# A change to a kernel

A Trainium2 kernel in raw Bass. Each change is traced through the code before it is run; then its result is given, and at the end why.

## The inputs

From the reference program:

~~~python
D_MODEL = 1024
BATCH = 1
SEQ = 256
DEPTH = 2
D_MIX = D_MODEL
GROUP_W = D_MIX // 4
HEAD_DIM = 64
GLA_HEADS = GROUP_W // HEAD_DIM
GLA_GATE_RANK = 16
GLA_GATE_NORMALIZER = 16.0
GLA_CHUNK = 64
FOX_HEADS = GROUP_W // HEAD_DIM
FOX_BLOCK = 128
SSM_HEADS = GROUP_W // HEAD_DIM
SSM_HEAD_DIM = HEAD_DIM
SSM_GROUPS = 2
SSM_STATE = 128
SSM_CONV = 4
SSM_CHUNK = 128
SSM_XBC = GROUP_W + 2 * SSM_GROUPS * SSM_STATE
SC_GROUPS = 4
SC_CONV = 3
D_FF = 2816
EPS = 1e-6
GLA_COLS = 4 * GROUP_W + GLA_GATE_RANK
FOX_COLS = 3 * GROUP_W + FOX_HEADS
SSM_COLS = GROUP_W + SSM_XBC + SSM_HEADS
SC_COLS = 3 * GROUP_W
IN_COLS = GLA_COLS + FOX_COLS + SSM_COLS + SC_COLS
NSA_HEADS = 8
NSA_KV_HEADS = 2
NSA_GROUP = NSA_HEADS // NSA_KV_HEADS
MOBA_HEADS = 8
MIX_WIDTH = (NSA_HEADS + MOBA_HEADS) * HEAD_DIM
ROT_DIM = HEAD_DIM // 4
ROPE_THETA = 500000.0
CMP_LEN = 32
CMP_STRIDE = 16
CMP_HIDDEN = 256
SLC_BLOCK = 64
SLC_TOPN = 16
WINDOW = 512
MOBA_BLOCK = 256
MOBA_TOPK = 3
def setup_inputs(seed=0):
    out = dict(first_inputs(seed))
    for name, value in second_inputs(seed + 1).items():
        if name != "x":
            out[name + "_2"] = value
    return out
def setup_inputs(seed=0):
    import zlib
    import numpy as np
    out = dict(_drawn_inputs(seed))
    spreads = {}
    factors = {'ffn1_norm': 3.231,
     'gla_b_gate': 3.86,
     'gla_norm': 8.0,
     'fox_b_forget': 2.673,
     'fox_q_norm': 6.02,
     'fox_k_norm': 7.46,
     'fox_out_norm': 4.628,
     'ssm_conv_b': 3.214,
     'ssm_norm': 4.972,
     'sc_out_norm': 5.037,
     'ffn2_norm': 5.89,
     'norm_ffn1_2': 8.0,
     'norm_mix_2': 8.0,
     'pos_ck_2': 8.0,
     'pos_cv_2': 18.985,
     'norm_ffn2_2': 8.0,
     'norm_final_2': 7.847}
    for name, (base, spread) in spreads.items():
        noise = np.random.default_rng([zlib.crc32(name.encode()), seed]).standard_normal(out[name].shape)
        drawn = base * np.exp(spread * noise) if base else spread * noise
        out[name] = jnp.asarray(drawn.astype(out[name].dtype))
    for name, factor in factors.items():
        out[name] = (out[name] * factor).astype(out[name].dtype)
    return out
~~~

## The kernel

This version passes the check below. Parts that the changes do not touch are left out, as marked.

~~~python
from contextlib import ExitStack
import numpy as np
import concourse.bass as bass
from concourse import mybir
F32 = mybir.dt.float32
F32R = mybir.dt.float32r
I32 = mybir.dt.int32
ALU = mybir.AluOpType
ACT = mybir.ActivationFunctionType
AX = mybir.AxisListType.X
P = 128
SEQ, D, FF, DEPTH = 256, 1024, 2816, 2
NT = SEQ // P
KD = D // P
GW, HD, H = 256, 64, 4
EPS = 1e-6
NEG = -1e30
SCALE = HD ** -0.5
SLOT = 1024
RING = 6
AHEAD = 4
STEPS = FF // P
FFN_SLOTS = 3 * STEPS
CHUNKS1 = 30
WO_SLOTS = KD
MIX1 = CHUNKS1 - 1 + WO_SLOTS
STAGES1 = CHUNKS1 + WO_SLOTS
NO_SLOT = 7
CMP_SLOTS = 4
CHUNKS = 31
MIX2 = CHUNKS + WO_SLOTS
LAYER1 = 2 * FFN_SLOTS + MIX1
LAYER2 = 2 * FFN_SLOTS + MIX2
N_SLOTS = DEPTH * (LAYER1 + LAYER2)
NCMP = 15
# ... lines 36 to 42 stand in the diff
    assert c != NO_SLOT
    return c - (c > NO_SLOT)
IP_BANK1 = [6, 5, 4, 7] + [6 - m % 2 for m in range(4, CHUNKS1 // 2)]
SCORED1, TURNED1 = {21: 0, 22: 1}, {22: 0, 23: 1}
AFTER1 = {9: (("gla_z", 0),), 15: (("xsT", 3), ("qk_sums", 4)), 16: (("rowsT", 2),),
          17: (("seg0", 0), ("seg1", 1), ("sc0", 7)), 18: (("fox_rq", 2), ("fox_rk", 3)), 19: (("seg2", 0), ("seg3", 1), ("sc1", 4)),
          21: (("ssd_y", 7),), 22: (("fox_o0", 4),), 23: (("fox_o1", 0), ("ssd_sums", 7)),
          24: (("gla_kd", 1), ("gla_att0", 2), ("gla_att1", 3), ("ssd_r", 7)), 25: (("fox_sums", 4),), 26: (("fox_r", 4),),
          27: (("gla_kv", 7),), 29: (("gla_o", 1),), 30: (("gla_sums", 2),), 31: (("gla_r", 2), ("sc_sums", 3)), 32: (("sc_r", 3),)}
BRANCHES = ("ssd", "fox", "gla", "sc")
GAIN_AT = {"gla": 0, "fox": 2, "ssd": 4, "sc": 6}
KSW, Q0, KVC, GATES, VSW, Q1, M0, MV0, M1, M2, M3, CK, MV1, CV = range(14)
FIRST = {KSW: 0, Q0: 2, KVC: 4, GATES: 6, VSW: 7, Q1: 9, M0: 11, MV0: 13, M1: 15, M2: 17, M3: 19, CK: 21, MV1: 25, CV: 27}
LAST = {m: (FIRST[m + 1] if m < CV else CHUNKS) - 1 for m in FIRST}
OF_CHUNK = {c: m for m in FIRST for c in range(FIRST[m], LAST[m] + 1)}
ENDED = {LAST[m] + 1: m for m in FIRST}
ROPED = [KSW, Q0, Q1, M0, M1, M2, M3]
IP_BANK = {KSW: 6, Q0: 4, KVC: 5, GATES: 6, VSW: 5, Q1: 6, M0: 5, MV0: 6, M1: 5, M2: 6, M3: 5, CK: 6, MV1: 5, CV: 0}
ROPE_AT = {LAST[m] + 1 + (m == KSW): m for m in ROPED}
NEIGHBOURS = [i + 8 if i < 8 else i - 8 if i < 16 else i for i in range(32)]
TAKEN = {6: (KVC,), 7: (Q0,), 8: (GATES,), 9: (VSW,), 11: (Q1,), 15: (MV0,), 27: (MV1,)}
PAIRS = 12
SCORED = {8: 0, 10: 1, 11: 2, 12: 3, 13: 4, 14: 5, 15: 6, 16: 7, 17: 8, 19: 9, 21: 10, 25: 11}
TURNED = {c + (5 if p == 10 else 2): p for c, p in SCORED.items()}
WEIGHED = {c + {9: 4, 10: 2, 11: 3}.get(p, 1): p for c, p in TURNED.items()}
HID0_TURNED, KC_DONE, CMP_SCORED, CMP_BACK, CMP_TURNED = 25, 27, 29, 30, 32
HID1_TURNED, VC_DONE, CMP_WEIGHED = CHUNKS, CHUNKS + 1, CHUNKS + 2
SKIPS = {MIX1: (8, 13, 18, 27, 31), MIX2: (4, 13, 19)}
# ... lines 71 to 96 left out
        self.of, self.count, self.fulls = {}, [0] * 8, [0] * 8
    def add(self, name, bank, by_slot=None, times=1):
        self.of[name] = (bank, self.count[bank], self.fulls[bank], by_slot)
# ... lines 100 to 109 left out
    for T in range(NT):
        for half in range(2):
# ... lines 112 to 114 left out
    for T in range(NT):
        for half in range(2):
# ... lines 117 to 202 left out
def build(nc, x_d, xt_d, w_d, gain_d, last_gain_d, par1_d, par2_d, con_d, out_d):
    with ExitStack() as ctx:
        def sb(name, shape, dt=F32):
            return ctx.enter_context(nc.sbuf_tensor(name, shape, dt))
        def sem(name):
            return ctx.enter_context(nc.semaphore(name))
        raw = sb("raw", [P, RING, SLOT])
        whi = sb("whi", [P, RING, SLOT], F32R)
        wlo = sb("wlo", [P, RING, SLOT], F32R)
        x = sb("x", [P, NT, D])
        xs = sb("xs", [P, NT, D])
# ... lines 214 to 227 left out
        stat = sb("stat", [P, 256])
# ... lines 229 to 241 left out
            pass
        def carve(fields):
            part, at = {}, 0
            for name, width in fields:
                if isinstance(width, str):
                    part[name] = part[width]
                else:
                    part[name] = at
                    at += width
            assert at <= MIX_W, at
            return part
        M1_ = carve([
            ("xbcs", 6 * SEQ), ("siluz", 512), ("silug", 512), ("lrT", SEQ), ("rows", 6 * SEQ), ("rsp", SEQ),
            ("FR", SEQ), ("FL", SEQ), ("DL", SEQ), ("DR", SEQ), ("gq", 512), ("gk", 512), ("gates", 3 * 512), ("eb", 512), ("enb", 512),
            ("fqk", 1024), ("fsq", 1024), ("fT", 1024), ("bv", 512), ("xd", 512), ("av", "xd"), ("avs", "lrT"),
            ("Lm", 1536), ("Mt", 1536), ("P", "Lm"), ("pt", "Mt"), ("kdT", "xbcs"), ("attT", "fqk"), ("states", "rows"), ("Y", "gates"),
            ("sq", "fsq"), ("dc", "fT"), ("dy", "Lm"),
            ("dt", 8), ("nm", 8), ("rowsum", 8), ("rl", 8), ("rf", 16), ("ralogx", 1)])
        M2_ = carve([
            ("kx", 1024), ("blk", 960), ("kr", 512), ("qraw", 1024), ("qr", 1024), ("mr", 2048),
            ("vsw", 512), ("mv", 1024), ("gate", 64), ("hidT", 512), ("hid", 128),
            ("hu", 128), ("hk", 64), ("hv", 128), ("hvr", 256), ("kc", 32), ("vcd", 512), ("cs", 256), ("cpT", 256),
            ("P", 2304), ("pt", 1536), ("nm", 8), ("rowsum", 8), ("fac", 8),
            ("cmx", 16), ("cfac", 16)])
        def m1(name, width):
            return mix[:, M1_[name]:M1_[name] + width]
        def m2(name, width):
            return mix[:, M2_[name]:M2_[name] + width]
# ... lines 270 to 275 stand in the diff
        hi_done = sem("hi_done")
        split_done = sem("split_done")
        slot_used = sem("slot_used")
        bank_full = [sem(f"bank_full{b}") for b in range(8)]
        bank_read = [sem(f"bank_read{b}") for b in range(8)]
        sq_done = sem("sq_done")
        ones_set = sem("ones_set")
        thi_done = sem("thi_done")
        lower_done, summed, rooted_done = sem("lower_done"), sem("summed"), sem("rooted_done")
        sg_done = sem("sg_done")
        hf_done = sem("hf_done")
        hhi_done = sem("hhi_done")
        act_own, dve_own = sem("act_own"), sem("dve_own")
        sm_max = sem("sm_max")
        events = {}
        def ev(name):
            if name not in events:
                events[name] = sem(name)
            return events[name]
        def wait_full(eng, L, name):
            b, _, _, by_slot = L.turns.of[name]
            if by_slot is None:
                eng.wait_ge(bank_full[b], L.fulls(name) + 1)
            else:
                eng.wait_ge(slot_used, L.slot0 + (by_slot + 1 + RING))
        def wait_drained(eng, L, name):
            b, k = L.bank(name)
            eng.wait_ge(bank_read[b], k + 2)
# ... lines 304 to 324 left out
        def split_columns(L, n):
            gated = L.blk and 0 <= n - L.gated < 3
            return slice(0, len(GATED_KS[n - L.gated]) * GATED if gated else SLOT)
# ... lines 328 to 354 left out
            if m in (Q0, Q1):
                c = (m == Q1) * 512
                return m2("qr", 1024)[:, c:c + 512]
            c = [M0, M1, M2, M3].index(m) * 512
            return m2("mr", 2048)[:, c:c + 512]
        y_sum = xs[:].rearrange("p t n -> p (t n)")[:, 0:1024]
        last_gain = mix[:, SPARE:SPARE + D]
        layers = [Layer(l, blk) for blk in range(2) for l in range(DEPTH)]
        behind = dict(zip(range(len(layers)), layers[1:]))
        block = ctx.enter_context(nc.Block())
        @block.sync
        def _(sp):
            def snap(value):
                return value if isinstance(value, int) else sp.snap(value)
            def load(L, n, i=0):
                place, uses = L.raw_use(n)
                slot = snap(L.slot0 + n + RING * i)
                last = L.before(n)
                if last in L.whole:
                    free = snap(L.slot0 + (last + 1 + RING))
                    sp.wait_ge(slot_used, free)
                else:
                    free = snap(L.splits(last) + RING * i)
                    sp.wait_ge(split_done, free)
                sp.dma_start(raw[:, place, :], w_d[bass.ds(slot, 1)].rearrange("a p n -> (a p) n")).then_inc(s_raw[place], 16)
            def layer(l, blk):
                L = Layer(l, blk)
# ... lines 382 to 388 stand in the diff
                        if n == 2:
                            for T in range(NT):
                                sp.dma_start(x[:, T, :], x_d[:, T, :]).then_inc(s_x[T], 16)
                with sp.Fori(0, FFN_SLOTS // RING - begun) as i:
                    for n in range(RING):
                        load(L, n, i + begun)
                row = snap(l + 0)
                done = snap(L.slot0 + RING)
                sp.wait_ge(slot_used, done)
                src, width = (par2_d, PAR2_W) if blk else (par1_d, PAR1_W)
                sp.dma_start(par[:, 0:width], src[bass.ds(row, 1)].rearrange("a p n -> (a p) n")).then_inc(s_par, 16)
                for n in range(FFN_SLOTS, FFN_SLOTS + mixer):
                    load(L, n)
                with sp.Fori(0, FFN_SLOTS // RING) as i:
                    for n in range(RING):
                        load(L, FFN_SLOTS + mixer + n, i)
                if L.deep == 2 * DEPTH - 1:
                    mixed = snap(L.slot0 + FFN_SLOTS + mixer + RING)
                    sp.wait_ge(slot_used, mixed)
                    sp.dma_start(last_gain, last_gain_d).then_inc(s_par, 16)
                row = snap(L.deep + 1)
                b, k = L.bank(("norm", 2, KD // 2 - 1))
                used = snap(k + 2)
                sp.wait_ge(bank_read[b], used)
                sp.dma_start(gain[:], gain_d[bass.ds(row, 1)].rearrange("a p n -> (a p) n")).then_inc(s_gain, 16)
            def last_uses(place):
                return (sum(p % RING == place for p in positions(MIX1)) + sum(p % RING == place for p in positions(MIX2))) * DEPTH
            for blk in range(2):
                for l in range(DEPTH):
                    layer(l, blk)
            sp.wait_ge(ev("first_ready"), 2)
            sp.dma_start(out_d[:, 0, :], xs[:, 0, :]).then_inc(s_out, 16)
            sp.wait_ge(ev("left_ready"), 1)
            sp.dma_start(out_d[:, NT - 1, 0:LEFT], xs[:, NT - 1, 0:LEFT]).then_inc(s_out, 16)
            sp.wait_ge(s_out, 3 * 16)
            sp.wait_ge(s_gain, 16 * (2 * DEPTH + 1))
            for place in range(RING):
                sp.wait_ge(s_raw[place], 16 * last_uses(place))
        @block.gpsimd
        def _(pool):
            def split_lo(L, n, i=0):
                place, _ = L.raw_use(n)
                pool.wait_ge(hi_done, L.splits(n) - RING + RING * i)
                cols = split_columns(L, n)
                nc.gpsimd.tensor_tensor(wlo[:, place, cols], raw[:, place, cols], whi[:, place, cols].bitcast(F32), ALU.subtract).then_inc(split_done, 1)
            def lower_half(n, half):
# ... lines 435 to 449 stand in the diff
            for L in layers:
                mixer = MIX2 if L.blk else MIX1
                begun = L.deep == 0
                if begun:
                    for n in range(4, RING):
                        split_lo(L, n)
                with pool.Fori(0, FFN_SLOTS // RING - begun) as i:
                    for n in range(RING):
                        split_lo(L, n, i + begun)
                for n in range(FFN_SLOTS, FFN_SLOTS + mixer):
                    if n not in L.whole:
                        split_lo(L, n)
                with pool.Fori(0, FFN_SLOTS // RING) as i:
                    for n in range(RING):
                        split_lo(L, FFN_SLOTS + mixer + n, i)
            power, v = stat[:, 16:17], stat[:, 24:24 + NT]
            pool.wait_ge(sq_done, 2 * DEPTH * 6 * NT)
            nc.gpsimd.memset(power, -0.5).then_inc(ev("power_set"), 1)
            pool.wait_ge(ev("power_set"), 1)
            for T in range(NT):
                pool.wait_ge(sq_done, 2 * DEPTH * 6 * NT + 2 * T + 2)
                nc.gpsimd.tensor_scalar(v[:, T:T + 1], stat[:, P + T:P + T + 1], stat[:, P + NT + T:P + NT + T + 1], EPS, ALU.add, ALU.add).then_inc(ev("last_mean"), 1)
                pool.wait_ge(ev("last_mean"), T + 1)
                nc.gpsimd.tensor_tensor(stat[:, T:T + 1], v[:, T:T + 1], power, ALU.pow).then_inc(ev("last_root"), 1)
        @block.tensor
        def _(pe):
            def wait_slot(L, n, i=0):
                pe.wait_ge(split_done, L.splits(n) + RING * i)
            def fm_part(L, n, out, ks, w, start, stop, ready=None, wide=False):
                r = L.pos[n] % RING
                for k in ks:
                    both, hi = turned_x(w, k), whi[:, r, k * P:(k + 1) * P]
# ... lines 482 to 488 left out
                for k in ks:
                    lo = wlo[:, r, k * P:(k + 1) * P]
# ... lines 491 to 508 left out
            def root_spread(L, w, name):
                out = claim(pe, L, name)
                pe.wait_ge(ev("root_ready"), 3 * L.deep + w + 1)
                for T in range(NT):
                    mm = pe.transpose(out[:, T * P:(T + 1) * P], stat[:, T:T + 1].to_broadcast([P, P]), ident)
                full(L, name, mm)
            def tm_half(L, n, out, T):
# ... lines 516 to 518 left out
                for k in range(KD):
                    r, c = L.pos[n + k // 4] % RING, (k % 4) * GW
                    hi, lo = whi[:, r, c:c + GW], wlo[:, r, c:c + GW]
# ... lines 522 to 531 left out
            def gated_part(L, j, T, out):
                r = L.pos[L.gated + j] % RING
                for i, k in enumerate(GATED_KS[j]):
                    hi, lo = whi[:, r, i * GATED:(i + 1) * GATED], wlo[:, r, i * GATED:(i + 1) * GATED]
# ... lines 536 to 540 left out
            def acc_part(L, n, ahi, alo, acc, half, T, first, last):
                r = L.pos[n] % RING
                o = (claim(pe, L, acc(T, half)) if first else psum(L, acc(T, half)))[:]
                hi, lo = whi[:, r, half * 512:(half + 1) * 512], wlo[:, r, half * 512:(half + 1) * 512]
# ... lines 545 to 565 left out
                        for T in range(NT):
                            mm = acc_part(L, n, ahi, alo, acc, half, T, False, n == last)
                        if half == 1:
                            mm.then_inc(slot_used, 1)
                            if n == slots[0][0]:
                                x_turned(*next_norm, 0)
            def last_tail(L, slots, acc):
                last = slots[-1][0]
                for n, ahi, alo, inputs_ready in slots:
                    inputs_ready()
                    wait_slot(L, n)
                    for half in range(2):
                        acc_part(L, n, ahi, alo, acc, half, 0, False, n == last)
                for half in range(2):
                    for n, ahi, alo, _ in slots:
                        mm = acc_part(L, n, ahi, alo, acc, half, NT - 1, False, n == last)
                        if half == 1:
                            mm.then_inc(slot_used, 1)
            def x_turned(L, w, half):
                for T in range(NT):
                    updated(pe, L, w, T, half)
                outs = [claim(pe, L, ("norm", w, j)) for j in (2 * half, 2 * half + 1)]
                for j, out in zip((2 * half, 2 * half + 1), outs):
                    for c in range(2):
                        for T in range(NT):
                            k = 2 * j + c
                            mm = pe.transpose(out[:, c * SEQ + T * P:c * SEQ + (T + 1) * P], x[:, T, k * P:(k + 1) * P], ident)
                    full(L, ("norm", w, j), mm)
# ... lines 594 to 610 stand in the diff
                    mm = pe.matmul(out[:, 0:SEQ], wlo[:, n, k * P:(k + 1) * P], thi[:, k, :], start=False, stop=k == KD - 1, skip_group_check=True)
                if half:
                    mm.then_inc(slot_used, 1)
            def first_steps(L):
                for j in range(KD // 2):
                    pe.sem_inc(bank_full[j], 1)
                for half in range(2):
                    for n in range(2):
                        first_half_tile(L, n, half)
                for half in range(2):
                    first_half_tile(L, 2, half)
                pe.wait_ge(s_con, 16)
                root_spread(L, 0, ("R", 0))
                for half in range(2):
                    first_half_tile(L, 3, half)
            def ffn(L, f, next_norm):
                base = f * (FFN_SLOTS + (MIX2 if L.blk else MIX1))
                steps0 = (2 * L.deep + f) * STEPS
                accs = lambda T, half: ("acc", f, T, half)
                def gate_up(n, s, turn, i=0, midway=None, wide=True):
                    b, k = L.bank(("up", f, s))
                    pe.wait_ge(bank_read[b], k + turn + 1)
                    fm_tile(L, base + n, bank[2 * s], i, 2 * f, midway=midway, wide=wide)
                    fm_tile(L, base + n + 1, bank[2 * s + 1], i, 2 * f, wide=wide)
                def h_ready(step, i=0):
                    b, k = L.bank(("up", f, step % 2))
                    pe.wait_ge(bank_read[b], k + step // 2 + 2 + i)
                def down(n, step, i=0, first=False):
# ... lines 639 to 665 left out
            half_rows = lambda h: slice(HD * h, HD * h + HD)
# ... lines 667 to 687 left out
                    fm_tile(L, n, out, w=1, midway=(lambda: root_spread(L, 1, ("R", "mix"))) if c == 2 else None)
                else:
                    fm_tile(L, n, out, ready=(lambda j: wait_drained(pe, L, ("norm", 1, j))) if c == 4 else None)
            def first_mixer(L):
# ... lines 692 to 728 left out
                def segments(heads):
# ... lines 730 to 734 left out
                    for h in heads:
                        rows = slice(32 * h, 32 * h + 4)
                        pe.matmul(out[h][:, 0:SEQ], DL[rows, 0:P], DR[rows, :], start=False, stop=False, skip_group_check=True)
                    for h in heads:
                        rows = slice(32 * h, 32 * h + 4)
# ... lines 740 to 766 left out
                def pair_scores(t):
# ... lines 768 to 773 left out
                    for T, cols in ((0, slice(0, P)), (1, slice(P, 3 * P))):
                        for e in range(2):
                            rows = half_rows(e)
                            pe.matmul(out[e][:, cols], fT[rows, 0, t, T * P:(T + 1) * P], fT[rows, 1, t, 0:(T + 1) * P], start=False, stop=False, skip_group_check=True)
                    for T, cols in ((0, slice(0, P)), (1, slice(P, 3 * P))):
                        for e in range(2):
                            h = 2 * t + e
                            rows = slice(32 * h, 32 * h + 4)
                            mm = pe.matmul(out[e][:, cols], FL[rows, T * P:(T + 1) * P], FR[rows, 0:(T + 1) * P], start=False, stop=(T == 1), skip_group_check=True)
# ... lines 783 to 807 left out
                def gla_scores():
                    out = [claim(pe, L, f"gla_att{e}") for e in range(2)]
                    wait_drained(pe, L, ("ip", GQ))
                    for T in range(NT):
                        for t in range(2):
                            c, tok = (2 * T + t) * P, slice(t * SEQ + T * P, t * SEQ + (T + 1) * P)
# ... lines 814 to 852 left out
                for c in range(2, STAGES1):
# ... lines 854 to 862 left out
                    else:
# ... lines 864 to 868 left out
                        elif c == STAGES1 - 2:
# ... lines 870 to 918 left out
            def second_mixer(L):
                kr, qr, mr = m2("kr", 512), m2("qr", 1024), m2("mr", 2048)
                vsw, mv = m2("vsw", 512), m2("mv", 1024)
                def chunk(c):
# ... lines 923 to 929 left out
                    elif c == FIRST[VSW]:
# ... lines 931 to 933 left out
                    elif c == LAST[VSW]:
                        gated_part(L, 1, 1, out).then_inc(slot_used, 1)
                        gated_part(L, 2, 1, out).then_inc(slot_used, 1)
                    elif m in (MV0, MV1):
                        tm_half(L, FFN_SLOTS + FIRST[m], out, c - FIRST[m])
                    elif m in (CK, CV):
# ... lines 940 to 942 left out
                def compress(c, s, n, out):
# ... lines 944 to 946 left out
                    pe.wait_ge(s_raw[place], 16 * uses + 16)
                    for k in range(4):
                        step = 4 * s + k
                        at, wide = (c * NCT + step) * 2 * NCMP, 32 if step < NCT - 1 else 2 * NCMP
                        mm = pe.matmul(out[32 * k:32 * k + wide, 0:256], m2("blk", 960)[:, at:at + wide], raw[:, place, k * 256:(k + 1) * 256],
                                       start=(s == 0), stop=(s == CMP_SLOTS - 1), skip_group_check=True)
                    mm.then_inc(slot_used, 1)
                def pair_scores(p):
# ... lines 955 to 962 left out
                    for h in range(2):
                        rows = slice(HD * h, HD * h + HD)
                        pe.matmul(out[h][:, 0:P], q[rows, 0:P], k[rows, 0:P], start=True, stop=False, skip_group_check=True)
                    for h in range(2):
                        rows = slice(HD * h, HD * h + HD)
# ... lines 968 to 1043 left out
                for c in range(2, MIX2):
# ... lines 1045 to 1054 left out
                    else:
# ... lines 1056 to 1061 left out
                        elif n < KD - 2:
# ... lines 1063 to 1065 left out
                        elif n == KD - 2:
# ... lines 1067 to 1083 left out
            pe.sem_inc(slot_used, RING)
            pe.wait_ge(ones_set, 1)
            for _ in range(WARM):
# ... lines 1087 to 1092 left out
        def _(act):
            def split_hi(L, n, i=0):
                place, uses = L.raw_use(n)
                act.wait_ge(s_raw[place], 16 * uses + 16 * i + 16)
                act.wait_ge(slot_used, L.slot0 + (L.before(n) + 1 + RING) + RING * i)
                cols = split_columns(L, n)
                nc.scalar.copy(whi[:, place, cols], raw[:, place, cols]).then_inc(hi_done, 1)
            def squares(L, w, half):
                for T in range(NT):
                    updated(act, L, w, T, half)
                    h = slice(half * 512, half * 512 + 512)
                    c = P + NT * half + T
                    nc.scalar.activation(xs[:, T, h], x[:, T, h], ACT.Square, scale=D ** -0.5,
                                     accum_out=stat[:, c:c + 1]).then_inc(sq_done, 1)
            def upper_x(L, w, half):
                for j in (2 * half, 2 * half + 1):
                    wait_full(act, L, ("norm", w, j))
                    for c in range(2):
                        k = 2 * j + c
                        nc.scalar.activation(turned_x(w, k)[:, 0, :], psum(L, ("norm", w, j))[:, c * SEQ:(c + 1) * SEQ], ACT.Copy,
                                             scale=gain_of(L, w, k)).then_inc(thi_done, 1)
            def root_kept(L, name):
                wait_full(act, L, name)
                drained(L, name, nc.scalar.copy(root[:], psum(L, name)[:, 0:SEQ]))
            def norm(L, w, soon):
                if w == 0:
                    act.wait_ge(s_gain, 16 * L.deep + 16)
                upper_x(L, w, 0)
                for n in soon[0:1]:
                    split_hi(L, n)
                squares(L, w, 0)
                for n in soon[1:2]:
                    split_hi(L, n)
                upper_x(L, w, 1)
                squares(L, w, 1)
                for n in soon[2:]:
                    split_hi(L, n)
                split_hi(L, ffn_slot(L, w))
            def first_norm(L):
                act.sem_inc(hi_done, 1)
                act.wait_ge(s_gain, 16)
                for half in range(2):
                    for k in range(4 * half, 4 * half + 4):
                        if k % 2 == 0:
# ... lines 1137 to 1146 stand in the diff
            def normalised(L):
                root_kept(L, ("R", "mix"))
                for j in range(KD // 2):
                    act.wait_ge(ev("rescaled"), 4 * L.deep + j + 1)
                    nc.scalar.copy(thi[:, 2 * j:2 * j + 2, :], psum(L, ("norm", 1, j))[:].rearrange("p (k n) -> p k n", k=2)).then_inc(ev("upper_again"), 1)
                    if j != 2:
                        split_hi(L, FFN_SLOTS + AHEAD + 1 + min(j, 2))
            def ffn(L, f, last=False):
                base = f * (FFN_SLOTS + (MIX2 if L.blk else MIX1))
                steps0 = (2 * L.deep + f) * STEPS
                def lower_kept(s, j, up, i=0):
                    act.wait_ge(slot_used, L.slot0 + (base + up + 1 + RING) + RING * i)
                    nc.scalar.copy(kept[:, s], tiles[s][:, :, SEQ:2 * SEQ]).then_inc(lower_done, 1)
                def step(s, j, between, behind, i=0, at=None):
                    c = s * SEQ if at is None else at
                    act.wait_ge(rooted_done, steps0 + (j + 1) + 2 * i)
                    nc.scalar.activation(kept[:, s, 0, :], tiles[s][:, 0, 0:SEQ], ACT.Silu).then_inc(sg_done, 1)
                    for n in between:
                        split_hi(L, base + n, i)
                    act.wait_ge(hf_done, steps0 + (j + 1) + 2 * i)
                    nc.scalar.copy(hhi[:, c:c + SEQ], tiles[s][:, 1, 0:SEQ]).then_inc(hhi_done, 1)
                    for n in behind:
                        split_hi(L, base + n, i)
                lower_kept(0, 0, 1)
                root_kept(L, ("R", f))
                step(0, 0, (), (5, 6))
                lower_kept(1, 1, 3)
                step(1, 1, (7,), (8, 9))
# ... lines 1175 to 1183 left out
            def first_mixer(L, own):
# ... lines 1185 to 1193 left out
                def with_squares(name, copy, square, done, source, scale=1.0):
                    wait_full(act, L, name)
                    nc.scalar.activation(square, source, ACT.Square).then_inc(done, 1)
                    drained(L, name, nc.scalar.activation(copy, source, ACT.Copy, scale=scale))
# ... lines 1198 to 1200 left out
                def pair_exps(t):
                    act.wait_ge(sm_max, L.l * 2 + (t + 1))
                    for e in range(2):
                        S, pr = psum(L, ("s", t, e)), m1("P", 1536)[:, (2 * t + e) * 384:(2 * t + e + 1) * 384]
                        for T, cols in ((0, slice(0, P)), (1, slice(P, 3 * P))):
                            f = T * 4 + t * 2 + e
                            ins = nc.scalar.activation(pr[:, cols], S[:, cols], ACT.Exp, bias=m1("nm", 8)[:, f:f + 1], accum_out=m1("rowsum", 8)[:, f:f + 1])
# ... lines 1208 to 1213 left out
                for c in range(STAGES1):
# ... lines 1215 to 1246 left out
                    if c == 30:
                        wait_full(act, L, "gla_o")
                        nc.scalar.activation(m1("sq", 1024)[:, 0:512], psum(L, "gla_o")[:], ACT.Square).then_inc(ev("gla_squares"), 1)
# ... lines 1250 to 1262 left out
                    if c == 14:
                        wait_drained(act, L, "gla_z")
                        gb = m1("gates", 1536)[:, 1024:1536]
                        nc.scalar.activation(m1("eb", 512), gb, ACT.Exp, scale=-1.0 / 16)
                        nc.scalar.activation(m1("enb", 512), gb, ACT.Exp, scale=1.0 / 16).then_inc(ev("gla_exp"), 1)
                    if c in SCORED1:
                        pair_exps(SCORED1[c])
                    if c == 23:
                        wait_drained(act, L, "ssd_y")
                        nc.scalar.activation(m1("sq", 1024)[:, 0:512], m1("Y", 1536)[:, 0:512], ACT.Square).then_inc(ev("ssd_squares"), 1)
                    if c == 30:
                        wait_drained(act, L, ("ip", DB))
                        nc.scalar.activation(m1("sq", 1024)[:, 512:1024], m1("dy", 512), ACT.Square).then_inc(ev("sc_squares"), 1)
# ... lines 1276 to 1279 left out
            def second_mixer(L, own):
# ... lines 1281 to 1284 left out
                def taken(m):
# ... lines 1286 to 1293 left out
                    elif m in (Q0, Q1):
# ... lines 1295 to 1297 left out
                    elif m in (GATES, VSW):
                        T = int(m == VSW)
                        nc.scalar.activation(m2("gate", 64)[:, T * 32:T * 32 + 24], out[:, GW:GATED], ACT.Exp, scale=-1.0).then_inc(ev("gates_exp"), 1)
# ... lines 1301 to 1303 left out
                def pair_exps(p):
                    act.wait_ge(sm_max, DEPTH * 2 + L.l * PAIRS + (p + 1))
                    for h in range(2):
                        S = psum(L, ("s", p, h))
                        pr = probs_of(p, h)
                        for T, cols in ((0, slice(0, P)), (1, slice(P, 3 * P))):
                            f = p % 2 * 4 + T * 2 + h
                            ins = nc.scalar.activation(pr[:, cols], S[:, cols], ACT.Exp, bias=m2("nm", 8)[:, f:f + 1],
                                                       accum_out=m2("rowsum", 8)[:, f:f + 1])
                        drained(L, ("s", p, h), ins)
                def pair_normal(p):
                    act.wait_ge(ev("fac_ready"), L.l * PAIRS + (p + 1))
                    for h in range(2):
                        pr = probs_of(p, h)
                        for T, cols in ((0, slice(0, P)), (1, slice(P, 3 * P))):
                            f = p % 2 * 4 + T * 2 + h
                            ins = nc.scalar.activation(pr[:, cols], pr[:, cols], ACT.Copy, scale=m2("fac", 8)[:, f:f + 1])
# ... lines 1321 to 1330 left out
                def hidden_exp(c):
                    act.wait_ge(ev(f"gelu_in{c}"), L.one)
                    part = lambda ap: ap.rearrange("p (t n) -> p t n", n=32)[:, :, 0:2 * NCMP]
                    nc.scalar.activation(part(psum(L, ("hidT", c))[:, 128:192]), part(m2("hu", 128)[:, c * 64:c * 64 + 64]), ACT.Exp,
                                         scale=-2.0 * 0.044715 * (2.0 / np.pi) ** 0.5).then_inc(ev(f"gelu_e{c}"), 1)
                for c in range(MIX2):
# ... lines 1337 to 1350 left out
                    if c - 1 == CMP_BACK:
                        act.wait_ge(ev("cmp_max"), L.one)
                        scores = psum(L, "cmp_s")[:, 0:256]
                        nc.scalar.activation(scores, scores, ACT.Exp, scale=SCALE).then_inc(ev("cmp_exp"), 1)
# ... lines 1355 to 1393 left out
            for T in range(NT):
                for half in range(2):
                    wait_drained(act, end, ("acc", 1, T, half))
                    h, c = slice(half * 512, half * 512 + 512), P + NT * half + T
                    nc.scalar.activation(mix[:, 4096 + 512 * (2 * T + half):4608 + 512 * (2 * T + half)], x[:, T, h], ACT.Square, scale=D ** -0.5, accum_out=stat[:, c:c + 1]).then_inc(sq_done, 1)
                    if (T, half) == (NT - 1, 0):
                        act.wait_ge(ev("last_root"), 1)
                        act.wait_ge(ev("gained"), 2)
                        nc.scalar.activation(xs[:, 0, 512:D], xs[:, 0, 512:D], ACT.Copy, scale=stat[:, 0:1]).then_inc(ev("first_ready"), 1)
            act.wait_ge(ev("last_root"), NT)
            act.wait_ge(ev("gained"), 2 * NT)
            nc.scalar.activation(xs[:, NT - 1, LEFT:D], xs[:, NT - 1, LEFT:D], ACT.Copy, scale=stat[:, NT - 1:NT]).then_inc(ev("right_ready"), 1)
            act.wait_ge(ev("right_ready"), 1)
            nc.scalar.dma_start(out_d[:, NT - 1, LEFT:D], xs[:, NT - 1, LEFT:D]).then_inc(s_out, 16)
        @block.vector
        def _(dve):
# ... lines 1410 to 1428 left out
            def roots(own, squares_done, ready):
                dve.wait_ge(sq_done, squares_done)
                zero, v, t, vh = (bank[7][:, 2 * i:2 * i + NT] for i in range(4))
                y = stat[:, 0:NT]
                own.link(dve.memset(zero, 0.0))
                for T in range(NT):
                    own.step(dve.scalar_tensor_tensor(v[:, T:T + 1], zero[:, 0:1], stat[:, P + T:P + T + 1], stat[:, P + NT + T:P + NT + T + 1],
# ... lines 1436 to 1441 left out
                for step in range(3):
                    own.link(dve.tensor_tensor(t, vh, y, ALU.mult))
                    own.link(dve.tensor_tensor(t, t, y, ALU.mult))
                    if step < 2:
                        own.link(dve.scalar_tensor_tensor(y, t, 1.5, y, ALU.add, ALU.mult))
                dve.scalar_tensor_tensor(y, t, 1.5, y, ALU.add, ALU.mult).then_inc(ready, 1)
            def lower_x(L, w, half):
                for j in (2 * half, 2 * half + 1):
                    dve.wait_ge(thi_done, 28 * L.deep + ((0, 8, 20)[w] + 2 * j + 2))
                    for c in range(2):
                        k = 2 * j + c
                        xhi, xlo = (turned_x(w, k)[:, i, :] for i in range(2))
                        ins = dve.scalar_tensor_tensor(xlo, psum(L, ("norm", w, j))[:, c * SEQ:(c + 1) * SEQ], gain_of(L, w, k),
                                                       xhi.bitcast(F32), ALU.mult, ALU.subtract)
                    if w == 1:
                        ins.then_inc(ev("early_lower"), 1)
                    else:
                        drained(L, ("norm", w, j), ins)
            def add_to_x(L, name, factor, half, tiles=range(NT)):
                for T in tiles:
                    wait_full(dve, L, name(T, half))
                    part = x[:, T, half * 512:(half + 1) * 512]
                    drained(L, name(T, half), dve.scalar_tensor_tensor(part, psum(L, name(T, half))[:], factor, part, ALU.mult, ALU.add))
            def norm(L, own, w, added=None):
                for half in range(2):
                    if added is not None:
                        add_to_x(*added, half)
# ... lines 1469 to 1478 stand in the diff
                    ins.then_inc(ev("first_lower"), 1)
                    if k % 2:
# ... lines 1481 to 1496 stand in the diff
                def scaled(j):
                    out = psum(L, ("norm", 1, j))
                    for c in range(2):
                        part = out[:, c * SEQ:(c + 1) * SEQ]
                        ins = dve.scalar_tensor_tensor(part, part, gain_of(L, 1, 2 * j + c), root[:], ALU.mult, ALU.mult)
                    ins.then_inc(ev("rescaled"), 1)
                def lower(j):
                    dve.wait_ge(ev("upper_again"), 4 * L.deep + j + 1)
                    drained(L, ("norm", 1, j), dve.tensor_tensor(tlo[:, 2 * j:2 * j + 2, :], psum(L, ("norm", 1, j))[:].rearrange("p (k n) -> p k n", k=2),
                                                                 thi[:, 2 * j:2 * j + 2, :].bitcast(F32), ALU.subtract))
                scaled(0)
                for j in range(1, KD // 2):
                    scaled(j)
                    lower(j - 1)
                lower(KD // 2 - 1)
            def rooted(own, L, m):
                out = psum(L, ("ip", m))[:].rearrange("p (t n) -> p t n", t=2)
                own.link(dve.tensor_tensor(out, out, root[:].unsqueeze(1).to_broadcast([P, 2, SEQ]), ALU.mult))
            def ffn(L, f):
                base = f * (FFN_SLOTS + (MIX2 if L.blk else MIX1))
                steps0 = (2 * L.deep + f) * STEPS
                def step(s, j, up, i=0, at=None, wide=True):
                    c = s * SEQ if at is None else at
                    both, gate, h = tiles[s][:, :, 0:SEQ], kept[:, s, 0, :], tiles[s][:, 1, 0:SEQ]
                    if wide:
                        dve.wait_ge(lower_done, (2 * L.deep + f) * (STEPS - 1) + (j + 1) + 2 * i)
                        dve.tensor_tensor(both, both, kept[:, s], ALU.add).then_inc(summed, 1)
# ... lines 1524 to 1532 left out
                    dve.tensor_tensor(hlo[:, c:c + SEQ], h, hhi[:, c:c + SEQ].bitcast(F32), ALU.subtract).then_inc(bank_read[2 * s + 1], 1)
# ... lines 1534 to 1547 left out
            def convolve(own, dst, src, weights, taps):
                for k in reversed(range(taps)):
                    back = taps - 1 - k
                    for t, d in enumerate(dst):
# ... lines 1552 to 1558 left out
                        elif t < len(dst) - 1:
# ... lines 1560 to 1563 left out
            def first_mixer(L, own):
# ... lines 1565 to 1638 left out
                def decayed(h):
                    g, part = h // 2, slice(h * 384, (h + 1) * 384)
# ... lines 1641 to 1646 left out
                def normal(name, i):
                    wait_full(dve, L, name)
                    gain_of_head = p1(("fqg", "fkg")[i])
                    part = slice(i * 512, (i + 1) * 512)
# ... lines 1651 to 1680 left out
                def scaled(b):
                    wait_full(dve, L, f"{b}_r")
                    out = psum(L, f"{b}_r")
                    for t in range(2):
                        part, g = slice(t * SEQ, (t + 1) * SEQ), GAIN_AT[b] + t
# ... lines 1686 to 1689 left out
                def lower(b, hi, lo):
                    own.wait()
                    dve.wait_ge(thi_done, 28 * L.deep + (16 + BRANCHES.index(b) + 1))
                    drained(L, f"{b}_r", dve.tensor_tensor(lo, two(psum(L, f"{b}_r")[:]), hi.bitcast(F32), ALU.subtract))
# ... lines 1694 to 1804 left out
            def second_mixer(L, own):
# ... lines 1806 to 1823 left out
                def pair_factors(p):
                    kind, r = pair_of(p)
                    f = slice(p % 2 * 4, p % 2 * 4 + 4)
# ... lines 1827 to 1840 left out
                def rope_products(m):
# ... lines 1842 to 1848 left out
                    elif m in (Q0, Q1):
# ... lines 1850 to 1903 left out
                def moba_remainders(p):
                    dve.wait_ge(thi_done, 28 * L.deep + (16 + p - 7))
                    hi, lo = (early[1][:, p - 8, i, :] for i in range(2))
                    drained(L, sums_of(p), dve.tensor_tensor(lo, psum(L, sums_of(p))[:, 0:SEQ], hi.bitcast(F32), ALU.subtract))
                def remainders_of_y(i, at, source):
                    dve.wait_ge(ev("y_upper"), L.l * 2 + (i + 1))
                    return dve.tensor_tensor(tlo[:, at:at + 2, :], source.rearrange("p (k n) -> p k n", k=2), thi[:, at:at + 2, :].bitcast(F32),
                                             ALU.subtract)
                for c in range(MIX2):
# ... lines 1913 to 1926 left out
                    if c - 1 == CMP_BACK:
# ... lines 1928 to 1930 left out
                        dve.tensor_tensor(s3, s3, bc(cmx.unsqueeze(2), [P, 16, 16]), ALU.subtract).then_inc(ev("cmp_max"), 1)
# ... lines 1932 to 1976 left out
            for b in range(8):
                dve.sem_inc(bank_read[b], 1)
            dve.sem_inc(split_done, RING)
# ... lines 1980 to 1992 left out
            for T in range(NT):
                for half in range(2):
                    add_to_x(end, acc, 0.5, half, (T,))
                    cols = slice(half * 512, half * 512 + 512)
                    wait_drained(dve, end, acc(T, half))
                    dve.tensor_tensor(xs[:, T, cols], x[:, T, cols], last_gain[:, cols], ALU.mult).then_inc(ev("gained"), 1)
                    if (T, half) == (NT - 1, 0):
                        dve.wait_ge(ev("gained"), 1)
                        dve.wait_ge(ev("last_root"), 1)
                        dve.tensor_scalar(xs[:, 0, 0:512], xs[:, 0, 0:512], stat[:, 0:1], None, ALU.mult).then_inc(ev("first_ready"), 1)
            dve.wait_ge(ev("gained"), 2 * NT)
            dve.wait_ge(ev("last_root"), NT)
            dve.tensor_scalar(xs[:, NT - 1, 0:LEFT], xs[:, NT - 1, 0:LEFT], stat[:, NT - 1:NT], None, ALU.mult).then_inc(ev("left_ready"), 1)
# ... lines 2006 to 2024 left out
    n, T = np.arange(16)[None, None, None, :], np.arange(NT)[None, :, None, None]
# ... lines 2026 to 2052 left out
def scattered(columns):
    out = np.zeros((D, P), np.float32)
# ... lines 2055 to 2073 left out
def second_mixer_slots(w_in, w_ck1, w_cv1, w_out):
    q, kv, gates, moba = np.split(w_in, [512, 1280, 1304], axis=1)
    q = q.reshape(D, 2, 4, HD)
    k_cmp, v_cmp, k_slc, v_slc, k_win, v_win = (kv[:, i * P:(i + 1) * P] for i in range(6))
    fm = lambda w: fm_slot(np.ascontiguousarray(w))
    by_branch = gates.reshape(D, 8, 3).transpose(0, 2, 1).reshape(D, 24)
    heads = [fm(q[:, :, r].reshape(D, P)) for r in range(4)]
# ... lines 2081 to 2083 left out
    gated = [np.zeros((P, SLOT), np.float32) for _ in GATED_KS]
# ... lines 2085 to 2135 left out
def kernel(**inputs):
# ... lines 2137 to 2141 left out
    arrays = {
        "x": np.ascontiguousarray(a["x"][0].reshape(NT, P, D).transpose(1, 0, 2)),
# ... lines 2144 to 2154 left out
    out_d = nc.dram_tensor("out_0_dram", (P, NT, D), F32, kind="ExternalOutput").ap()
    build(nc, *args, out_d)
    result = run_bass_kernel_spmd(nc, [{f"in_{n}_dram": v for n, v in arrays.items()}], core_ids=[0])
    return np.asarray(result.results[0]["out_0_dram"]).transpose(1, 0, 2).reshape(1, SEQ, D)
~~~

## The check

Each version is built for the chip and then run in the instruction-level simulator with its race detector on. The run must end, and the outputs must be finite and agree with the reference within bounds. A version can fail by a data race, a semaphore race, a deadlock, NaN or inf, wrong values, a read of memory that it has not written, or a refusal by the build. The simulator fills memory that was never written with NaN and refuses most reads of bytes that still belong to an earlier tile.

## Change 1, to the kernel above

~~~diff
--- before.py
+++ after.py
@@ -36,7 +36,7 @@
 NCT = 16
 MIX_W = 16600
 SPARE = 8192
-WARM = 10
+WARM = 15
 LEFT = 640
 XBC1, XBC2, XBC0, ROWS, ZG, GG, FQ, FK, GQ, GK, FV, GV, DC, DV, DB = range(CHUNKS1 // 2)
 def slot1(c):
@@ -270,6 +270,7 @@
         xt = mix[:, SPARE:SPARE + KD * SEQ].rearrange("p (k n) -> p k n", k=KD)
         s_x = [sem(f"x_loaded{T}") for T in range(NT)]
         s_xt = [sem(f"xt_loaded{part}") for part in range(3)]
+        s_left = sem("first_left_loaded")
         s_rest = sem("rest_of_con_loaded")
         s_con, s_par, s_gain, s_out = sem("con_loaded"), sem("par_loaded"), sem("gain_loaded"), sem("out_stored")
         s_raw = [sem(f"raw_loaded{i}") for i in range(RING)]
@@ -382,7 +383,10 @@
                 mixer = MIX2 if blk else MIX1
                 begun = L.deep == 0
                 if begun:
-                    for n in range(RING):
+                    for half in range(2):
+                        cols = slice(half * 512, half * 512 + 512)
+                        sp.dma_start(raw[:, 0, cols], w_d[0, :, cols]).then_inc((s_left, s_raw[0])[half], 16)
+                    for n in range(1, RING):
                         load(L, n)
                         if n == 1:
                             sp.dma_start(xt[:, 4:8], xt_d[:, 4:8]).then_inc(s_xt[2], 16)
@@ -435,15 +439,17 @@
                 cols = slice(half * 512, half * 512 + 512)
                 return nc.gpsimd.tensor_tensor(wlo[:, n, cols], raw[:, n, cols], whi[:, n, cols].bitcast(F32), ALU.subtract)
             pool.wait_ge(split_done, RING)
-            pool.wait_ge(s_raw[0], 16)
-            nc.gpsimd.tensor_copy(whi[:, 0, 512:SLOT], raw[:, 0, 512:SLOT]).then_inc(ev("early_hi_right"), 1)
-            for n in range(3):
-                if n == 0:
-                    pool.wait_ge(ev("early_hi_right"), 1)
-                else:
-                    pool.wait_ge(hi_done, n + 1)
-                pool.wait_ge(ev("early_rest"), n + 1)
-                lower_half(n, 1).then_inc(split_done, 1)
+            for half in range(2):
+                cols = slice(half * 512, half * 512 + 512)
+                pool.wait_ge((s_left, s_raw[0])[half], 16)
+                nc.gpsimd.tensor_copy(whi[:, 0, cols], raw[:, 0, cols]).then_inc(ev("first_hi"), 1)
+            pool.wait_ge(ev("first_hi"), 2)
+            for n in range(2):
+                pool.wait_ge(ev("early_rest"), n + 3)
+                pool.sem_inc(split_done, 1)
+            pool.wait_ge(hi_done, 3)
+            pool.wait_ge(ev("early_rest"), 5)
+            lower_half(2, 1).then_inc(split_done, 1)
             pool.wait_ge(hi_done, 4)
             lower_half(3, 0).then_inc(ev("fourth_rest"), 1)
             lower_half(3, 1).then_inc(split_done, 1)
@@ -594,17 +600,19 @@
             def first_half_tile(L, n, half):
                 out, first = bank[n], half * (KD // 2)
                 if n == 0:
-                    pe.wait_ge(ev(("early_hi", "early_hi_right")[half]), 1)
+                    pe.wait_ge(ev("first_hi"), half + 1)
                 else:
                     pe.wait_ge(hi_done, n + 1)
                 for k in range(first, first + KD // 2):
                     if n == 0:
                         pe.wait_ge(ev("first_lower"), k + 1)
                     pe.matmul(out, whi[:, n, k * P:(k + 1) * P], turned[:, k].rearrange("p c n -> p (c n)"), start=k == 0, stop=False, skip_group_check=True)
-                if half:
+                if n < 2:
+                    pe.wait_ge(ev("early_rest"), 1 + n + 2 * half)
+                elif half:
                     pe.wait_ge(split_done, n + 1 + RING)
-                elif n < 3:
-                    pe.wait_ge(ev("early_rest"), n + 1)
+                elif n == 2:
+                    pe.wait_ge(ev("early_rest"), 5)
                 else:
                     pe.wait_ge(ev("fourth_rest"), 1)
                 for k in range(first, first + KD // 2):
@@ -1137,10 +1145,11 @@
                             act.wait_ge(s_xt[min(k // 2, 2)], 16)
                         nc.scalar.activation(thi[:, k, :], xt[:, k, :], ACT.Copy, scale=gain_of(L, 0, k)).then_inc(thi_done, 1)
                     split_hi(L, 1 + half)
-                act.wait_ge(s_x[0], 16)
-                for half in range(2):
-                    h, c = slice(half * 512, half * 512 + 512), P + NT * half
-                    nc.scalar.activation(xs[:, 0, h], x[:, 0, h], ACT.Square, scale=D ** -0.5, accum_out=stat[:, c:c + 1]).then_inc(sq_done, 1)
+                for T in range(NT):
+                    act.wait_ge(s_x[T], 16)
+                    for half in range(2):
+                        h, c = slice(half * 512, half * 512 + 512), P + NT * half + T
+                        nc.scalar.activation(xs[:, T, h], x[:, T, h], ACT.Square, scale=D ** -0.5, accum_out=stat[:, c:c + 1]).then_inc(sq_done, 1)
                 split_hi(L, 3)
                 split_hi(L, AHEAD)
                 nc.scalar.dma_start(con[:, P:CON_W], con_d[:, P:CON_W]).then_inc(s_rest, 16)
@@ -1469,10 +1478,9 @@
                     lower_x(L, w, half)
                 roots(own, L.deep * (6 * NT) + (w + 1) * 2 * NT, ev("root_ready"))
             def first_norm(L, own):
-                def lower_first(n):
-                    dve.tensor_tensor(wlo[:, n, 0:512], raw[:, n, 0:512], whi[:, n, 0:512].bitcast(F32), ALU.subtract).then_inc(ev("early_rest"), 1)
-                dve.wait_ge(s_raw[0], 16)
-                dve.tensor_copy(whi[:, 0, 0:512], raw[:, 0, 0:512]).then_inc(ev("early_hi"), 1)
+                def lower_first(n, half):
+                    cols = slice(half * 512, half * 512 + 512)
+                    dve.tensor_tensor(wlo[:, n, cols], raw[:, n, cols], whi[:, n, cols].bitcast(F32), ALU.subtract).then_inc(ev("early_rest"), 1)
                 for k in range(KD):
                     dve.wait_ge(thi_done, k + 1)
                     ins = dve.scalar_tensor_tensor(tlo[:, k, :], xt[:, k, :], gain_of(L, 0, k), thi[:, k, :].bitcast(F32), ALU.mult, ALU.subtract)
@@ -1481,16 +1489,15 @@
                         dve.wait_ge(ev("first_lower"), k + 1)
                         dve.sem_inc(bank_read[k // 2], 1)
                     if k == 3:
-                        dve.wait_ge(ev("early_hi"), 1)
-                        lower_first(0)
+                        dve.wait_ge(ev("first_hi"), 1)
+                        lower_first(0, 0)
                         dve.wait_ge(hi_done, 2)
-                        lower_first(1)
+                        lower_first(1, 0)
+                dve.wait_ge(ev("first_hi"), 2)
+                lower_first(0, 1)
+                lower_first(1, 1)
                 dve.wait_ge(hi_done, 3)
-                lower_first(2)
-                dve.wait_ge(s_x[1], 16)
-                for half in range(2):
-                    h, c = slice(half * 512, half * 512 + 512), P + NT * half + 1
-                    dve.scalar_tensor_tensor(xs[:, 1, h], x[:, 1, h], 1.0 / D, x[:, 1, h], ALU.mult, ALU.mult, accum_out=stat[:, c:c + 1]).then_inc(sq_done, 1)
+                lower_first(2, 0)
                 roots(own, 2 * NT, ev("root_ready"))
             def normalised(L):
                 wait_drained(dve, L, ("R", "mix"))
~~~

### Trace

1. Hunks in diff order:
- `WARM` goes from 10 to 15.
- A new semaphore `s_left` is added.
- SP loads slot 0 into `raw[:, 0]` as two half DMAs, on `s_left` and `s_raw[0]`; `load` starts at n = 1.
- Pool copies both halves of `whi[:, 0]` and counts `first_hi`. It raises `split_done` by `sem_inc` for slots 0 and 1, and subtracts only the right half of slot 2.
- PE waits on `first_hi` and on `early_rest` at 1 to 5.
- ACT squares both x tiles.
- DVE drops the left copy and the T=1 squares. It subtracts (0,0), (1,0), (0,1), (1,1), (2,0), one `early_rest` each.

2. Warm-up. Does the count index anything? The loop is `for _ in range(WARM)`, so nothing is indexed, and the matmuls precede the first tiles on PE. Their body is left out. They follow `pe.sem_inc(slot_used, RING)`, so ACT's first `slot_used` waits do not depend on their number. In the old code DVE wrote its xs squares without any wait on PE, so an operand for these matmuls in xs would already have been unordered.

3. The new DMA. `w_d[0, :, cols]` is [128, 512] and `raw[:, 0, cols]` is [128, 512], both F32, with no cast on the SP queue. Each half adds 16 to its own semaphore, so neither count can be filled by the other half. `s_raw[0]` still receives exactly 16 for the first use. `split_hi` at the next use of place 0 therefore still waits for 32, and the final `last_uses` totals are unchanged. The wait inside `load(L, 0)` disappears; it guarded an earlier user of the place, and slot 0 is the first. The x and xt loads hang on n == 1 and n == 2, which the loop still visits.

4. Semaphore number. `s_left` and `first_hi` come in; `early_hi` and `early_hi_right` go out. The net change is zero. A search of the printed lines for the old names finds no surviving wait: PE's tuple, pool's wait and DVE's k == 3 wait are all replaced.

5. High part of slot 0. Pool waits `s_left` ≥ 16 and copies columns 0:512, then waits `s_raw[0]` ≥ 16 and copies 512:1024. The copy is F32 to F32R in SBUF, the form pool already used on the right half, so it is legal for the engine. `first_hi` becomes 1, then 2, from completions on a single engine. The Trainium skill's GPSIMD page warns that consecutive Pool instructions are no barrier between its cores. Here the two copies touch disjoint columns, and an instruction completes only when all eight cores are done. Consumers wait on the semaphore.

6. Pool's counts. `split_done` starts at RING = 6 from DVE.
- Slot 0: `wait_ge(first_hi, 2)`, then `early_rest` ≥ 3, gives 7.
- Slot 1: `early_rest` ≥ 4 gives 8.
- Slot 2: `hi_done` ≥ 3 and `early_rest` ≥ 5, then `lower_half(2, 1)` gives 9.
- Slot 3 gives 10.

Can a bare `sem_inc` fire early, as a sequencer instruction? It does not drain pool's datapath, but the only earlier pool work is the two copies, and `first_hi` ≥ 2 proves them complete. DVE's subtractions are proved by `early_rest`. The increments stay ordered, 7 and 8 before the engine-attached 9.

7. DVE's order. `early_rest` values are (0,0)=1, (1,0)=2, (0,1)=3, (1,1)=4, (2,0)=5. Reads:
- (0,0) follows `first_hi` ≥ 1, itself after `s_left`.
- (1,0) and (1,1) follow `hi_done` ≥ 2. ACT's values are 1 by `sem_inc`, then 2, 3, 4, 5 for slots 1 to 4, so 2 means the whole of `whi[:, 1]` and a landed `raw[:, 1]`.
- (0,1) follows `first_hi` ≥ 2.
- (2,0) follows `hi_done` ≥ 3.

Every operand has a writer ordered before it.

8. PE. The printed order is (n0,h0), (n1,h0), (n0,h1), (n1,h1), then slot 2's halves. The formula `1 + n + 2 * half` gives 1, 2, 3, 4, exactly matching DVE's order. Slot 2 takes `early_rest` ≥ 5 on the left and `split_done` ≥ 9 on the right. Slot 3 takes `fourth_rest` and 10. High reads use `first_hi` ≥ half + 1 for slot 0 and `hi_done` ≥ 2, 3, 4 for the others. Moving operands still wait `first_lower` ≥ k + 1 at n == 0, and k = 4..7 are waited at (n0,h1) before (n1,h1).

9. Reuse of the places. Could `load(L, 6)` overwrite `raw[:, 0]` during DVE's new right-half read? It waits for `splits(0)`. The body is left out, but PE's `n + 1 + RING` puts slot 0 at 7, and 7 comes after `early_rest` ≥ 3. Slot 1 releases at 8, after ≥ 4; ACT's read of `raw[:, 1]` is covered because DVE passed `hi_done` ≥ 2. That refill's `s_raw[0]` increments come after pool's ≥ 16 wait, so this wait cannot be met by another load. For `whi[:, 0]`, ACT's `split_hi` of slot 6 waits `slot_used`, which PE raises after its `early_rest` ≥ 3 wait; DVE's reads and pool's writes are therefore finished. Slot 1 has the same chain through ≥ 4, and slot 2 through `split_done` ≥ 9, which covers pool's and DVE's halves. Pool's later `split_lo` into `wlo[:, 0]` follows `hi_done` of slot 6.

10. Squares. ACT now writes `xs[:, T, h]` and stat column P + NT*half + T: 128, 130, 129, 131. The old DVE columns for T = 1 were P + 1 and P + 3, which agree. Square with scale D^-0.5 gives x²/D, equal to the old product. `sq_done` reaches 4, and `roots(own, 2 * NT, ...)` waits for 4.

The removed DVE wait on `s_x[1]`: does a later DVE access to `x[:, 1]` lose its order? ACT waits `s_x[1]` before its third increment, and DVE waits for all four in `roots`, so both the load and ACT's reads precede DVE's later additions. Later ACT squares into xs first wait, in `updated`, for DVE's additions, which come after `roots`.

11. Deadlock. Pool's copies depend on DMA and on DVE's starting increments only. DVE (0,0) needs a pool copy and `thi_done` ≥ 4; (1,0) needs ACT's `split_hi(L, 1)`, which waits for DMA and the initial `slot_used`. ACT then finishes k = 4..7 and slot 2 without waiting on DVE or PE. DVE reaches 5, then pool gives 9 and 10. `roots` needs ACT's squares, placed before `split_hi(L, 3)`, and x, which SP issues after n = 2. SP's first-use loads need at most the initial increments. `root_spread` on PE waits for `roots`, while DVE has no new wait on PE. No cycle appears.

12. The riskiest change is early release of slots 0 and 1 by `pool.sem_inc(split_done, 1)`, since DVE now reads their raw halves. `pool.wait_ge(ev("early_rest"), n + 3)` closes it, with `first_hi` ≥ 2 covering pool's own work. The left-out helpers (`raw_use`, `splits`, the warm-up body) leave a small doubt. No fault follows from the printed lines, so the forecast is that the version passes.

Verdict before the run: it passes the check (chance of passing: 90 in 100).

### Result

The version passed the check. It also gave the right result on a Trainium2 chip.

## Why change 1 passed

A near version failed with a data race:

~~~text
RaceCondition: Single-core race (core 0)
WRITE(raw) without proper synchronization with prior op READ(raw) which is Pool instruction #6, but this WRITE is only synchronized with Pool instructions through #5. The current op is SDMA packets on HWDGE queue of SP (qSPDynamicHW) engines 0,1,2,3,4,5,6,7,8,9,10,11,12,13,14,15 (#10 on engine 0).
Prior Instruction I-909 :  PL TensorCopy wait:S[raw_loaded0]>=16 out=[dt.float32r@whi_set+512:[[6144, 128], [1, 512]]] in=[dt.float32@raw_set+512:[[6144, 128], [1, 512]]]  update:S[first_hi]++1
[cut]
~~~

From that version to this one:

~~~diff
--- before.py
+++ after.py
@@ -444,6 +444,7 @@
                 pool.wait_ge((s_left, s_raw[0])[half], 16)
                 nc.gpsimd.tensor_copy(whi[:, 0, cols], raw[:, 0, cols]).then_inc(ev("first_hi"), 1)
+            pool.wait_ge(ev("first_hi"), 2)
             for n in range(2):
-                pool.wait_ge(ev("early_rest"), 2 * n + 2)
+                pool.wait_ge(ev("early_rest"), n + 3)
                 pool.sem_inc(split_done, 1)
             pool.wait_ge(hi_done, 3)
~~~

The riskiest place is the release of `raw[:, 0]` to SP's refill. `load` waits on `split_done`, and pool now raises it for slots 0 and 1 with a bare `pool.sem_inc(split_done, 1)`. By the Trainium skill's PSUM page, a sequencer instruction waits only for earlier work to be dispatched, so this increment proves nothing about pool's right-half `tensor_copy`, which reads `raw[:, 0, 512:1024]`.

Two lines keep it right. `pool.wait_ge(ev("first_hi"), 2)` requires both copies to complete. `pool.wait_ge(ev("early_rest"), n + 3)` requires 3 for slot 0 and 4 for slot 1. Value 3 comes from DVE's `lower_first(0, 1)`, the last DVE read of `raw[:, 0]`, itself after `first_hi` ≥ 2. Either line orders pool's own copy; only the second covers DVE's right-half read.

The near version had neither. For n = 0 it waited for `2 * n + 2` = 2, reached once `lower_first(0, 0)` and `lower_first(1, 0)` are done, which needs only the first of pool's two copies (`first_hi` ≥ 1). The increment to 7 could release the refill while the right copy was reading. The message names that pair: the SP DMA's WRITE(raw) against Pool instruction #6, I-909, with order established only through #5. DVE's read was exposed too, likely; the message does not name it.

The trace in hindsight. The forecast was right. Step 6 decided it: it treated `pool.sem_inc` as no completion signal and closed it by `first_hi` ≥ 2 and `early_rest` ≥ 3 and 4. Step 9 carried that to SP's refill at `split_done` 7, the write in the near version's message.

Step 11 is false in "without waiting on DVE or PE": `split_hi(L, 2)` runs `act.wait_ge(slot_used, ...)`, a semaphore that PE raises. PE's starting `pe.sem_inc(slot_used, RING)` likely meets it, so no cycle follows.

Steps 2 and 9 leaned on left-out lines, the warm-up body and `splits`. The pass settles these doubts for the simulator, and the correct result on the chip shows that run worked.

To carry over. When a bare `sem_inc` replaces an increment attached to the last reader of a buffer, check that the waits before it prove completion of every reader on every engine, including the issuing engine's own. Count the shared semaphore in the order the other engine raises it, here left of slot 0, left of slot 1, then right of slot 0.
